# A change to a kernel

A Trainium2 kernel in Tile. Each change is traced through the code before it is run; then its result is given, and at the end why.

## The inputs

From the reference program:

~~~python
D_MODEL = 1024
BATCH = 1
SEQ = 1024
DEPTH = 2
HEAD_DIM = 64
N_HEADS_TOTAL = D_MODEL // HEAD_DIM
N_MEM_HEADS = 4
N_MIX_HEADS = N_HEADS_TOTAL - N_MEM_HEADS
D_MIX = N_MIX_HEADS * HEAD_DIM
D_MEMQ = N_MEM_HEADS * HEAD_DIM
MEM_TOKENS = 256
D_FF = 2816
CONV_WIDTH = 3
ROPE_THETA = 10000.0
Q_BLOCK = 128
DILATED_BRANCHES = ((128, 1), (512, 4), (2048, 16))
N_MIXERS = 2
N_A_LAYERS = (DEPTH + 1) // 2
N_B_LAYERS = DEPTH // 2
FOX_IN = 3 * D_MIX + N_MIX_HEADS + D_MEMQ
DIL_IN = 3 * D_MIX + D_MEMQ
NORM_EPS = 1e-6
NEG = -1e30
kernel_name = 'hybrid_fox_dilated_memory_convffn'
_drawn_inputs = setup_inputs
def setup_inputs(seed: int = 0) -> dict:
    key = jax.random.key(seed)
    ks = jax.random.split(key, 16)
    f32 = jnp.float32
    nrm = lambda k, shape, scale: jax.random.normal(k, shape, f32) * scale
    forget_bias_init = 3.0
    return {
        'x': nrm(ks[0], (BATCH, SEQ, D_MODEL), 1.0),
        'mem': nrm(ks[1], (BATCH, MEM_TOKENS, D_MODEL), 1.0),
        'norm_mix': 1.0 + nrm(ks[2], (DEPTH, D_MODEL), 0.1),
        'norm_mem': 1.0 + nrm(ks[3], (DEPTH, D_MODEL), 0.1),
        'norm_ffn': 1.0 + nrm(ks[4], (DEPTH, D_MODEL), 0.1),
        'w_in_fox': nrm(ks[5], (N_A_LAYERS, D_MODEL, FOX_IN), D_MODEL ** -0.5),
        'b_forget': forget_bias_init + nrm(ks[6], (N_A_LAYERS, N_MIX_HEADS), 0.5),
        'w_in_dil': nrm(ks[7], (N_B_LAYERS, D_MODEL, DIL_IN), D_MODEL ** -0.5),
        'w_mem_kv': nrm(ks[8], (DEPTH, D_MODEL, 2 * D_MEMQ), D_MODEL ** -0.5),
        'w_out': nrm(ks[9], (DEPTH, D_MODEL, D_MODEL), D_MODEL ** -0.5),
        'w_up': nrm(ks[10], (DEPTH, D_MODEL, 2 * D_FF), D_MODEL ** -0.5),
        'conv_w': nrm(ks[11], (DEPTH, CONV_WIDTH, 2 * D_FF), CONV_WIDTH ** -0.5),
        'conv_b': nrm(ks[12], (DEPTH, 2 * D_FF), 0.02),
        'w_down': nrm(ks[13], (DEPTH, D_FF, D_MODEL), D_FF ** -0.5),
        'norm_final': 1.0 + nrm(ks[14], (D_MODEL,), 0.1),
    }
def setup_inputs(seed=0):
    import zlib
    import numpy as np
    out = dict(_drawn_inputs(seed))
    spreads = {}
    factors = {'norm_mem': 4.923, 'conv_b': 2.773}
    for name, (base, spread) in spreads.items():
        noise = np.random.default_rng([zlib.crc32(name.encode()), seed]).standard_normal(out[name].shape)
        drawn = base * np.exp(spread * noise) if base else spread * noise
        out[name] = __import__('jax').numpy.asarray(drawn.astype(out[name].dtype))
    for name, factor in factors.items():
        out[name] = (out[name] * factor).astype(out[name].dtype)
    return out
~~~

## The kernel

This version passes the check below.

~~~python
import itertools
import concourse.bass as bass
from concourse import mybir
from concourse._compat import with_exitstack
F32 = mybir.dt.float32
R32 = mybir.dt.float32r
BF16 = mybir.dt.bfloat16
AF = mybir.ActivationFunctionType
ALU = mybir.AluOpType
AX = mybir.AxisListType
P = 128
T = 1024
KD = 8
NT = T // P
HT = 512
MT = 256
NMIX = 12
NPAIR = NMIX // 2
FFC = 22
GROUPS = [4, 4, 4, 4, 2, 4]
EPS = 1e-6
WC = 512
BIG = 3.0e38
@with_exitstack
def trunk(ctx, tc, a, out):
    nc = tc.nc
    sb = ctx.enter_context(tc.tile_pool(name="sb", bufs=1))
    pp = ctx.enter_context(tc.tile_pool(name="ps", bufs=1, space=bass.MemoryType.PSUM))
    dram = ctx.enter_context(tc.tile_pool(name="dram", bufs=1, space=bass.MemoryType.DRAM))
    def big(name, dt=R32):
        return sb.tile([P, 8, 2 * P], dt, tag="v", name=name, bufs=3)
    def qk(name, dt=R32):
        return sb.tile([P, T], dt, tag="qk", name=name, bufs=10)
    def ptt(name, shape, dt=R32):
        return sb.tile(shape, dt, tag="pt", name=name, bufs=6)
    def yt(name):
        return sb.tile([P, T], F32, tag="P", name=name, bufs=3)
    def tab(name):
        return sb.tile([P, T], F32, tag="tab", name=name, bufs=3)
    def sqt(name, dt=F32):
        return sb.tile([P, HT], dt, tag="sq", name=name, bufs=5)
    def small(name, w=4, tag="m", bufs=8):
        return sb.tile([P, w], F32, tag=tag, name=name, bufs=bufs)
    NB = {"s": 3, "p": 2, "tp": 2, "o": 1}
    def bank(tag, name="bk"):
        return pp.tile([P, HT], F32, tag=tag, name=name, bufs=NB[tag])
    def psp():
        return bank("p")
    rot = {}
    def bank_of(key, tags):
        rot[key] = rot.get(key, -1) + 1
        return bank(tags[rot[key] % len(tags)])
    ident = sb.tile([P, P], F32, name="ident")
    ones = sb.tile([P, P], F32, name="ones")
    identb = sb.tile([P, P], BF16, name="identb")
    trim = sb.tile([P, P], BF16, name="trim")
    gains = sb.tile([P, 7, KD], F32, name="gains")
    mhalf = sb.tile([P, 4], F32, name="mhalf")
    zero = sb.tile([P, MT], BF16, name="zero")
    nc.vector.memset(ones, 1.0)
    nc.vector.memset(mhalf, -0.5)
    nc.vector.memset(zero, 0.0)
    nc.scalar.dma_start(gains, a["gains"])
    nc.scalar.dma_start(ident, a["c_ident"])
    nc.scalar.dma_start(identb, a["c_identb"])
    nc.scalar.dma_start(trim, a["c_trim"])
    o_scr = [[dram.tile([P, T], F32, name=f"oscr{l}_{c}") for c in range(KD)] for l in range(2)]
    h_scr = [[dram.tile([P, HT], F32, name=f"hscr{c}_{h}") for h in range(2)] for c in range(KD)]
    c_scr = dram.tile([NMIX, T], F32, name="cscr")
    def move(dst, src):
        nc.sync.dma_start(dst.bitcast(F32) if dst.dtype == R32 else dst,
                          src.bitcast(F32) if src.dtype == R32 else src)
    def load_w(src, cols=1024):
        hi = sb.tile([P, 1024], R32, tag="whi", name="whi", bufs=3)
        lo = sb.tile([P, 1024], R32, tag="wlo", name="wlo", bufs=3)
        if len(src.shape) == 3:
            src = src.rearrange("p k n -> p (k n)")
        for c0 in range(0, cols, WC):
            w = slice(c0, min(cols, c0 + WC))
            n = w.stop - w.start
            raw = sb.tile([P, WC], F32, tag="wraw", name="wraw", bufs=4)
            nc.sync.dma_start(raw[:, :n], src[:, w])
            nc.scalar.copy(hi[:, w], raw[:, :n])
            nc.gpsimd.tensor_tensor(lo[:, w], raw[:, :n], hi[:, w].bitcast(F32), op=ALU.subtract)
        return hi, lo
    def x_tiles(half):
        return (sb.tile([P, KD, HT], R32, tag=f"xh{half}", name=f"xh{half}"),
                sb.tile([P, KD, HT], R32, tag=f"xl{half}", name=f"xl{half}"))
    def norm_rb(acc, psum, n=4):
        return list(norm_stages(acc, psum, n))[-1]
    def norm_stages(acc, psum, n=4):
        st = psum()
        for t in range(n):
            nc.tensor.matmul(st[:, t:t + 1], lhsT=acc[:, t * P:(t + 1) * P], rhs=ones[:, 0:1], start=True, stop=True)
        ms = small("nms")
        nc.vector.tensor_scalar(ms[:, :n], st[:, :n], 1.0 / T, EPS, op0=ALU.mult, op1=ALU.add)
        rs = small("nrs")
        nc.gpsimd.tensor_tensor(rs[:, :n], ms[:, :n], mhalf[:, :n], op=ALU.pow)
        dg = sqt("dg").rearrange("p (n q) -> p n q", n=4)
        nc.vector.tensor_tensor(dg[:, :n, :], ident.unsqueeze(1).to_broadcast([P, n, P]),
                                rs[:, :n].unsqueeze(2).to_broadcast([P, n, P]), op=ALU.mult)
        yield None
        rb = psum()
        nc.tensor.matmul(rb[:, :n * P], lhsT=ones, rhs=dg[:, :n, :], start=True, stop=True)
        yield rb
    def square_acc(acc, h, first, sq=None):
        w = h.shape[-1]
        if first:
            nc.scalar.activation(acc[:, :w], h, AF.Square)
            return
        sq = (sq or sqt)("sq")
        nc.scalar.activation(sq[:, :w], h, AF.Square)
        nc.vector.tensor_tensor(acc[:, :w], acc[:, :w], sq[:, :w], op=ALU.add)
    def norm_split(h_k, rb, gi, hi, lo):
        for k in range(KD):
            w = h_k(k).shape[-1]
            xn = sqt("xn")
            nc.vector.scalar_tensor_tensor(xn[:, :w], h_k(k), gains[:, gi, k:k + 1], rb[:, :w],
                                           op0=ALU.mult, op1=ALU.mult)
            nc.scalar.copy(hi(k), xn[:, :w])
            eng = nc.gpsimd if k % 2 else nc.vector
            eng.tensor_tensor(lo(k), xn[:, :w], hi(k).bitcast(F32), op=ALU.subtract)
    def mm3g(ps, whi, wlo, xhi, xlo, nk, cost=0):
        for k in range(nk):
            nc.tensor.matmul(ps, lhsT=whi(k), rhs=xhi(k), start=(k == 0), stop=False)
            nc.tensor.matmul(ps, lhsT=whi(k), rhs=xlo(k), start=False, stop=False)
            nc.tensor.matmul(ps, lhsT=wlo(k), rhs=xhi(k), start=False, stop=(k == nk - 1))
            yield 3 * cost
    def run(g):
        for _ in g:
            pass
    def mm3(*args):
        run(mm3g(*args))
    def cols(w, n=P):
        return lambda k: w[:, k * n:(k + 1) * n]
    def put_v(dst, ps):
        s = ps.rearrange("p (h d) -> p h d", h=2)
        f = dst.rearrange("p h (s d) -> p (h s) d", s=2)
        dh = f[:, 0::3, :]
        nc.scalar.copy(dh, s)
        nc.vector.tensor_tensor(f[:, 1:3, :], s, dh.bitcast(F32), op=ALU.subtract)
    X = [None, None]
    O = {}
    H = {}
    PART = {}
    KORD = list(range(NPAIR - 2)) + [NPAIR, NPAIR + 1, NPAIR - 2, NPAIR - 1]
    def h_tiles(half):
        if half == 0:
            t = [big("h0", F32).rearrange("p a b -> p (a b)").rearrange("p (n t) -> p n t", n=4) for _ in range(2)]
            H[0] = lambda n: t[n // 4][:, n % 4, :]
        else:
            t = big("h1", F32).rearrange("p a b -> p (a b)").rearrange("p (n t) -> p n t", n=4)
            u = [yt("h1").rearrange("p (n t) -> p n t", n=2) for _ in range(2)]
            H[1] = lambda n: t[:, n, :] if n < 4 else u[n // 2 - 2][:, n % 2, :]
    def load_h(l, n, half, dst=None):
        nc.sync.dma_start((dst or H[half])(n), a["xT"][:, n, half * HT:half * HT + HT] if l == 0 else h_scr[n][half])
    def load_o(l, half, cs):
        if (l, half) not in O:
            O[l, half] = x_tiles(half)
        oh, ol = O[l, half]
        for c in cs:
            raw = sqt("oraw")
            nc.sync.dma_start(raw, o_scr[l][c][:, half * HT:half * HT + HT])
            nc.scalar.copy(oh[:, c, :], raw)
            nc.gpsimd.tensor_tensor(ol[:, c, :], raw, oh[:, c, :].bitcast(F32), op=ALU.subtract)
    def residual(ps, n, half, src=None):
        nc.vector.tensor_tensor(H[half](n), (src or H[half])(n), ps, op=ALU.add)
    def x_split(half, rb, gi):
        X[half] = x_tiles(half)
        xh, xl = X[half]
        norm_split(H[half], rb, gi, lambda k: xh[:, k, :], lambda k: xl[:, k, :])
    def out_final(l, half, acc, psum):
        oh, ol = O[l, half]
        c = NPAIR - 1
        hi, lo = load_w(a["wol"][l])
        for n in range(KD):
            ps = psum(n)
            mm3(ps, lambda k: cols(hi)(n), lambda k: cols(lo)(n), lambda k: oh[:, c, :], lambda k: ol[:, c, :], 1)
            residual(ps, n, half, PART[l] if half else None)
            square_acc(acc, H[half](n), n == 0)
            yield n
    def attention_phase(l):
        with tc.manual_schedule(engines={mybir.EngineType.PE}):
            if l == 0:
                z = small("z", NT * NMIX, "z", 1).rearrange("p (t h) -> p t h", t=NT)
                bfb = small("bfb", NMIX, "bfb", 1)
                nc.scalar.dma_start(bfb, a["bf"])
            vts = {}
            def proj_v(g):
                wf = (l == 0 and g == 0)
                n = 268 if wf else 256
                kb = 3 if wf else 4
                hl, tiles = [], []
                def half_of(half):
                    if half == 0:
                        if wf:
                            hl.extend(load_w(a["wvf"][:, 3 * i:min(3 * i + 3, KD), :], cols=n * min(3, KD - 3 * i))
                                      for i in range(3))
                        else:
                            hl.extend(load_w(a[f"wv{l}"][g, i]) for i in range(2))
                        tiles.extend(big("vt").rearrange("p t (h d) -> p t h d", h=2) for _ in range(2))
                        vts[2 * g], vts[2 * g + 1] = tiles
                    xh, xl = X[half]
                    for tt in range(4):
                        t = 4 * half + tt
                        ts_ = slice(tt * P, tt * P + P)
                        ps = psp()
                        yield from mm3g(ps[:, :n], lambda k: xh[:, k, ts_], lambda k: xl[:, k, ts_],
                                        lambda k: hl[k // kb][0][:, (k % kb) * n:(k % kb) * n + n],
                                        lambda k: hl[k // kb][1][:, (k % kb) * n:(k % kb) * n + n], KD, 113)
                        if wf:
                            nc.vector.tensor_tensor(z[:, t, :], ps[:, 256:268], bfb, op=ALU.add)
                        for pr in range(2):
                            put_v(tiles[pr][:, t, :, :], ps[:, pr * P:(pr + 1) * P])
                return half_of(0), half_of(1)
            def proj_fm(hl, half, rope):
                hi, lo = hl
                hs = slice(half * HT, half * HT + HT)
                xh, xl = X[half]
                ps = psp()
                yield from mm3g(ps, cols(hi), cols(lo), lambda k: xh[:, k, :], lambda k: xl[:, k, :], KD, 216)
                if not rope:
                    return ps, nc.vector
                q, qs = sqt("ropeq"), sqt("ropeqs")
                for b in range(4):
                    nc.scalar.copy(qs[32 * b:32 * b + 32, :], ps[32 * (b ^ 1):32 * (b ^ 1) + 32, :])
                nc.vector.tensor_tensor(q, ps, ropec[:, hs], op=ALU.mult)
                nc.gpsimd.tensor_tensor(qs, qs, ropes[:, hs], op=ALU.mult)
                nc.vector.tensor_tensor(q, q, qs, op=ALU.add)
                return q, nc.gpsimd
            def proj_q(wi, half, dst, rope):
                if half == 0:
                    dst["w" + str(wi)] = load_w(a[f"wq{l}"][wi])
                    dst["q"] = qk("qa"), qk("qb")
                src, eng = yield from proj_fm(dst["w" + str(wi)], half, rope)
                hs = slice(half * HT, half * HT + HT)
                for i, t in enumerate(dst["q"]):
                    r, o = slice(64 * i, 64 * i + 64), slice(64 - 64 * i, 128 - 64 * i)
                    nc.scalar.copy(t[r, hs], src[r, :])
                    eng.tensor_tensor(t[o, hs], src[r, :], t[r, hs].bitcast(F32), op=ALU.subtract)
            def proj_k(wi, half, dst, rope):
                if half == 0:
                    dst["w" + str(wi)] = load_w(a[f"wq{l}"][wi])
                    dst["k"], dst["kl"] = (qk("ka"), qk("kb")), qk("kl")
                src, eng = yield from proj_fm(dst["w" + str(wi)], half, rope)
                hs = slice(half * HT, half * HT + HT)
                for i, t in enumerate(dst["k"]):
                    r, o = slice(64 * i, 64 * i + 64), slice(64 - 64 * i, 128 - 64 * i)
                    nc.scalar.copy(t[r, hs], src[r, :])
                    move(t[o, hs], t[r, hs])
                    eng.tensor_tensor(dst["kl"][r, hs], src[r, :], t[r, hs].bitcast(F32), op=ALU.subtract)
            ops = {p: {} for p in range(NPAIR)}
            def proj_qk(p, half):
                yield from proj_q(2 + 2 * p, half, ops[p], l == 1)
                yield from proj_k(3 + 2 * p, half, ops[p], l == 1)
            def scores(y, m, qst, q2, kst, k2, i, nk, bias, tri):
                qs = slice(i * P, (i + 1) * P)
                npc = (nk + HT - 1) // HT
                for pc in range(npc):
                    c0, c1 = pc * HT, min(nk, pc * HT + HT)
                    s = bank("s")
                    mask = tri and pc == npc - 1
                    sw = s[:, :c1 - c0]
                    nc.tensor.matmul(sw, lhsT=qst[:, qs], rhs=kst[:, c0:c1], start=True, stop=False)
                    nc.tensor.matmul(sw, lhsT=q2[:, qs], rhs=k2[:, c0:c1], start=False, stop=not mask)
                    if mask:
                        nc.tensor.matmul(s[:, c1 - c0 - P:c1 - c0], lhsT=identb, rhs=trim, start=False, stop=True)
                    nc.vector.tensor_tensor_reduce(
                        out=y[:, c0:c1], in0=sw, in1=bias(c0, c1), scale=-0.125,
                        scalar=BIG if pc == 0 else m[:, pc - 1:pc],
                        op0=ALU.add, op1=ALU.min, accum_out=m[:, pc:pc + 1])
                nc.scalar.activation(y[:, :nk], y[:, :nk], AF.Exp, bias=m[:, npc - 1:npc], scale=-1.0,
                                     accum_out=m[:, 2:3])
                nc.vector.reciprocal(m[:, 3:4], m[:, 2:3])
                nc.vector.tensor_scalar(y[:, :nk], y[:, :nk], m[:, 3:4], None, op0=ALU.mult)
            def transpose_p(y, j0, nj, ph, pl):
                tp = bank("tp").rearrange("p (j q) -> p j q", j=4)
                for jj in range(nj):
                    j = j0 + jj
                    nc.tensor.transpose(tp[:, jj, :], y[:, j * P:(j + 1) * P], ident)
                nc.scalar.copy(ph, tp[:, :nj, :])
                nc.vector.tensor_tensor(pl, tp[:, :nj, :], ph.bitcast(F32), op=ALU.subtract)
            def fold(o, odd, c, half):
                rows = slice(64, 128) if odd else slice(0, 64)
                other = slice(0, 64) if odd else slice(64, 128)
                t = sqt("fold")
                nc.scalar.copy(t[rows, :], o[other, :])
                nc.vector.tensor_tensor(t[rows, :], o[rows, :], t[rows, :], op=ALU.add)
                if c == NPAIR - 1:
                    oh, ol = O[l, half]
                    nc.scalar.copy(oh[rows, c, :], t[rows, :])
                    nc.vector.tensor_tensor(ol[rows, c, :], t[rows, :], oh[rows, c, :].bitcast(F32), op=ALU.subtract)
                    return
                nc.sync.dma_start(o_scr[l][c][rows, half * HT:half * HT + HT], t[rows, :])
            def new_m():
                return small("m")
            def mem_kv(kms, vm):
                mh = [ptt(f"mh{i}", [P, 4, MT]) for i in range(2)]
                ml = [ptt(f"ml{i}", [P, 4, MT]) for i in range(2)]
                macc = sqt("macc")
                mT = [yt(f"mT{i}").rearrange("p (k t) -> p k t", k=4) for i in range(2)]
                for i in range(2):
                    nc.sync.dma_start(mT[i], a["memT"][:, 4 * i:4 * i + 4, :])
                for k in range(KD):
                    square_acc(macc, mT[k // 4][:, k % 4, :], k == 0)
                rb = norm_rb(macc, psp, 2)
                mhk, mlk = (lambda k: mh[k // 4][:, k % 4, :]), (lambda k: ml[k // 4][:, k % 4, :])
                norm_split(lambda k: mT[k // 4][:, k % 4, :], rb, 3 * l + 1, mhk, mlk)
                for c in range(2):
                    hi, lo = load_w(a["wkm"][l, c])
                    ps = psp()
                    mm3(ps[:, :MT], cols(hi), cols(lo), mhk, mlk, KD)
                    t = sqt("kmn", R32).rearrange("p (x t) -> p x t", x=2)
                    nc.scalar.copy(t[:, 0, :], ps[:, :MT])
                    nc.vector.tensor_tensor(t[:, 1, :], ps[:, :MT], t[:, 0, :].bitcast(F32), op=ALU.subtract)
                    for half in range(2):
                        src = t[half * 64:half * 64 + 64, :, :]
                        move(kms[c][0:64, :, half, :], src)
                        move(kms[c][64:128, :, half, :], src)
                hl = [load_w(a["wvm"][l, i]) for i in range(2)]
                for t in range(2):
                    ps = psp()
                    ts_ = slice(t * P, (t + 1) * P)
                    mm3(ps[:, :256], lambda k: mhk(k)[:, ts_], lambda k: mlk(k)[:, ts_],
                        lambda k: cols(hl[k // 4][0], 256)(k % 4), lambda k: cols(hl[k // 4][1], 256)(k % 4), KD)
                    for pr in range(2):
                        put_v(vm[:, t, 2 * pr:2 * pr + 2, :], ps[:, pr * P:(pr + 1) * P])
            def x_norm(half):
                hs = slice(half * HT, half * HT + HT)
                acc = sqt("xacc")
                xs = []
                for k in range(0, KD, 2):
                    t = yt("xT") if half and k < 4 else ptt("xT", [P, T], F32)
                    t = t.rearrange("p (k t) -> p k t", k=2)
                    xs.append(t)
                    for kk in range(2):
                        nc.sync.dma_start(t[:, kk, :], a["xT"][:, k + kk, hs])
                        square_acc(acc, t[:, kk, :], k + kk == 0,
                                   lambda name: sb.tile([P, HT], F32, tag="v", name=name, bufs=3))
                rb = norm_rb(acc, psp)
                X[half] = x_tiles(half)
                xh, xl = X[half]
                norm_split(lambda k: xs[k // 2][:, k % 2, :], rb, 0, lambda k: xh[:, k, :], lambda k: xl[:, k, :])
            def mem_attn(qms, kms, vm):
                st = {}
                seq = [(c, hh, i) for c in range(2) for hh in range(2) for i in range(NT)]
                D = 2
                for s in range(len(seq) + D + 1):
                    if s < len(seq):
                        c, hh, i = seq[s]
                        y, m = sqt("ym"), new_m()
                        q, km = qms[c][hh], kms[c]
                        scores(y, m, q, q, km[:, 0, hh, :], km[:, 1, hh, :], i, MT, lambda c0, c1: zero, False)
                        st[s] = y
                    b = s - D - 1
                    if b >= 0 and seq[b][2] % 2 == 1:
                        c, hh, i = seq[b]
                        if i % 4 == 1:
                            st["o"] = bank("o")
                        q0 = (i // 2 % 2) * MT
                        pt = st.pop(("pt", b // 2))
                        for j in range(2):
                            for x in range(2):
                                nc.tensor.matmul(st["o"][:, q0:q0 + MT], lhsT=vm[:, j, 2 * c + hh, :],
                                                 rhs=pt[:, x, j, :], start=(j == 0 and x == 0), stop=(j == 1 and x == 1))
                        if i % 4 == 3:
                            fold(st["o"], hh == 1, NPAIR + c, i // 4)
                    b = s - D
                    if 0 <= b < len(seq):
                        i = seq[b][2]
                        if i % 2 == 0:
                            st["pt", b // 2] = ptt("ptm", [P, 2, 2, MT])
                        pt = st["pt", b // 2]
                        iw = slice((i % 2) * P, (i % 2 + 1) * P)
                        transpose_p(st.pop(b), 0, 2, pt[:, 0, :, iw], pt[:, 1, :, iw])
                    yield 0
            def early_o(half):
                load_o(l, half, KORD[:-2])
                return
                yield
            def out_part(half):
                load_o(l, half, KORD[-2:-1])
                oh, ol = O[l, half]
                if half == 0:
                    h_tiles(0)
                    dst = H[0]
                else:
                    hp = [qk("hp", F32).rearrange("p (n t) -> p n t", n=2) for _ in range(4)]
                    dst = PART[l] = lambda n: hp[n // 2][:, n % 2, :]
                for n in range(KD):
                    load_h(l, n, half, dst)
                for n in range(KD):
                    hi, lo = load_w(a["wo"][l, n])
                    ps = psp()
                    yield from mm3g(ps, lambda k: cols(hi)(KORD[k]), lambda k: cols(lo)(KORD[k]),
                                    lambda k: oh[:, KORD[k], :], lambda k: ol[:, KORD[k], :], KD - 1, 216)
                    nc.vector.tensor_tensor(dst(n), dst(n), ps, op=ALU.add)
            def out_last():
                acc = sqt("acc")
                for n in out_final(l, 0, acc, lambda n: psp()):
                    yield 648
                g = norm_stages(acc, psp)
                while True:
                    yield None
                    rb = next(g)
                    if rb is not None:
                        break
                x_split(0, rb, 3 * l + 2)
            def forget():
                cu = yt("cu")
                nc.scalar.dma_start(cu, a["c_cum"])
                w = NT * NMIX
                zf = z.rearrange("p t h -> p (t h)")
                e = [sqt(f"fz{i}")[:, :w] for i in range(4)]
                nc.vector.scalar_tensor_tensor(e[0], zf, -1.0, zf, op0=ALU.mult, op1=ALU.max)
                nc.scalar.activation(e[0], e[0], AF.Exp, scale=-1.0)
                nc.vector.tensor_scalar(e[1], e[0], 1.0, None, op0=ALU.add)
                nc.vector.tensor_scalar(e[2], e[1], -1.0, None, op0=ALU.add)
                nc.vector.tensor_tensor(e[0], e[0], e[2], op=ALU.subtract)
                nc.vector.reciprocal(e[2], e[1])
                nc.vector.tensor_tensor(e[0], e[0], e[2], op=ALU.mult)
                nc.scalar.activation(e[1], e[1], AF.Ln)
                nc.vector.tensor_tensor(e[0], e[0], e[1], op=ALU.add)
                lf = e[3]
                nc.vector.scalar_tensor_tensor(lf, zf, 0.0, e[0], op0=ALU.min, op1=ALU.subtract)
                yield None
                crow = yt("crow")
                for half in range(2):
                    ps = psp()
                    nt = 4 * half + 4
                    for t in range(nt):
                        c0 = max(t * P - half * HT, 0)
                        g0 = half * HT + c0 - t * P
                        nc.tensor.matmul(ps[:NMIX, c0:HT], lhsT=lf[:, t * NMIX:(t + 1) * NMIX],
                                         rhs=cu[:, g0:g0 + HT - c0], start=(t == 0), stop=(t == nt - 1))
                    nc.scalar.copy(crow[:NMIX, half * HT:half * HT + HT], ps[:NMIX, :])
                nc.sync.dma_start(c_scr, crow[:NMIX, :])
            class Fill:
                def __init__(self):
                    self.q, self.now, self.credit, self.rate = [], 0, 0.0, 0.0
                def add(self, gen, cst, dl, early=-1000, name=None):
                    self.q.append([gen, cst, dl, early, name])
                def at(self, now):
                    self.now, cum, self.rate = now, 0.0, 0.0
                    for it in self.q:
                        if it[3] > now:
                            break
                        cum += it[1]
                        self.rate = max(self.rate, cum / max(it[2] - now, 0.5))
                    self.credit = min(self.credit, 0.0)
                def go(self, frac):
                    self.credit += self.rate * frac
                    while self.credit > 0 and self.q and self.q[0][3] <= self.now:
                        self.step()
                def step(self):
                    cst = next(self.q[0][0], None)
                    if cst is None:
                        self.q.pop(0)
                    else:
                        self.credit -= cst
                        self.q[0][1] -= cst
                def need(self, name):
                    while any(it[4] == name for it in self.q):
                        self.step()
                def drain(self):
                    while self.q:
                        self.step()
            qmd = [{}, {}]
            for half in range(2):
                if l == 0:
                    x_norm(half)
                for c in range(2):
                    run(proj_q(c, half, qmd[c], False))
            qms = [d["q"] for d in qmd]
            vk = big("vk").rearrange("p a b -> p (a b)")
            kms = [k.rearrange("p (x h t) -> p x h t", x=2, h=2) for k in (vk[:, T:], qk("km"))]
            vm = vk[:, :T].rearrange("p (t h d) -> p t h d", t=2, h=4)
            mem_kv(kms, vm)
            if l == 1:
                ropec, ropes, toep = tab("ropec"), tab("ropes"), tab("toep")
                nc.sync.dma_start(ropec, a["c_ropec"])
                nc.sync.dma_start(ropes, a["c_ropes"])
                nc.sync.dma_start(toep, a["c_toep"])
            fill = Fill()
            QK, V, OP = 48 * 216, 96 * 113, 168 * 216
            v0 = proj_v(0)
            if l == 0:
                f = forget()
                fill.add(v0[0], V, 0)
                fill.add(v0[1], V, 0)
                fill.add(f, 0, 0)
                fill.add(proj_qk(0, 0), QK, 0)
                fill.add(f, 0, 0)
                fill.add(proj_qk(0, 1), QK, 0)
            else:
                fill.add(proj_qk(0, 0), QK, 0)
                fill.add(proj_qk(0, 1), QK, 0)
                fill.add(v0[0], V, 0)
                fill.add(v0[1], V, 6, name=("vb", 0))
            for s, _ in enumerate(mem_attn(qms, kms, vm)):
                fill.at(s - 32 - 3)
                fill.go(1.0)
            while len(fill.q) > l:
                fill.step()
            for p in range(1, NPAIR):
                g = p // 2
                v = proj_v(g) if p % 2 == 0 else None
                fill.add(proj_qk(p, 0), QK, 16 * p - (1.5, 2.5)[l], 16 * p - 16, ("a", p))
                fill.add(proj_qk(p, 1), QK, 16 * p + (2.5, 1.5)[l], 16 * p - 16, ("b", p))
                if p == NPAIR - 1:
                    fill.q.insert(-1, [early_o(0), 0, 200, -1000, None])
                if v:
                    fill.add(v[0], V, 16 * p + 2, 16 * p - 13, ("va", p))
                    fill.add(v[1], V, 16 * p + 6, 16 * p - 13, ("vb", p))
            fill.add(early_o(1), 0, 200)
            fill.add(out_part(0), OP, 94, 83, "o0")
            fill.add(out_part(1), OP, 104, 84, "o1")
            seq = [(p, hh, i) for p in range(NPAIR) for hh in range(2) for i in range(NT)]
            st = {}
            D = 2
            def emit_s(s):
                p, hh, i = seq[s]
                qst, kst, kl = ops[p]["q"], ops[p]["k"], ops[p]["kl"]
                if i == 0 and l == 0:
                    cb = tab("cb")
                    nc.sync.dma_start(cb, c_scr[2 * p + hh:2 * p + hh + 1, :].to_broadcast([P, T]))
                    st["cb"] = cb
                if l == 0:
                    cb = st["cb"]
                    bias = lambda c0, c1: cb[:, c0:c1]
                else:
                    bias = lambda c0, c1: toep[:, (7 - i) * P + c0:(7 - i) * P + c1]
                y, m = yt("y"), new_m()
                rows = slice(64 * hh, 64 * hh + 64)
                scores(y, m, qst[hh], qst[hh][rows, :], kst[hh], kl[rows, :], i, (i + 1) * P, bias, l == 0)
                st["y", s] = y
            def emit_t(s):
                p, hh, i = seq[s]
                y = st.pop(("y", s))
                iw = slice((i % 2) * P, (i % 2 + 1) * P)
                for jb in range(i // 4 + 1):
                    key = ("pt", s // 2, jb)
                    if key not in st:
                        st[key] = (ptt("pth", [P, 4, MT]), ptt("ptl", [P, 4, MT]))
                    ph, pl = st[key]
                    nj = min(4, i + 1 - 4 * jb)
                    transpose_p(y, 4 * jb, nj, ph[:, :nj, iw], pl[:, :nj, iw])
            def emit_pv(s):
                p, hh, i = seq[s]
                qq = i // 2
                if qq % 2 == 0:
                    st["o"] = bank("o")
                o = st["o"]
                q0 = (qq % 2) * MT
                for j in range(i + 1):
                    off = P if j == i else 0
                    for x in range(2):
                        nc.tensor.matmul(o[:, q0 + off:q0 + MT], lhsT=vts[p][:, j, hh, :],
                                         rhs=st["pt", s // 2, j // 4][x][:, j % 4, off:MT],
                                         start=(j == 0 and x == 0), stop=(j == i and x == 1))
                if qq % 2 == 1:
                    fold(o, hh == 1, p, qq // 2)
            last = out_last()
            LAST = len(seq) - 5 + D + 1
            for s in range(len(seq) + D + 1):
                if s < len(seq):
                    p, i = s // 16, s % 16
                    if i in (0, 4):
                        fill.need(("ab"[i // 4], p))
                    fill.at(s)
                    emit_s(s)
                else:
                    fill.at(s)
                b = s - D - 1
                if b % 2 == 1:
                    fill.go(.6)
                    if b >= 0:
                        if b % 16 in (1, 5):
                            fill.need(("v" + "ab"[b % 16 // 4], b // 16))
                        emit_pv(b)
                    if s == LAST:
                        fill.need("o0")
                        while next(last, None) is not None:
                            fill.step()
                    fill.go(.1)
                else:
                    fill.go(.5)
                if 0 <= s - D < len(seq):
                    emit_t(s - D)
                if s in (LAST + 2, LAST + 3):
                    next(last, None)
                fill.go(0.30 if b % 2 == 1 else 0.50)
            fill.drain()
    def ffn_phase(l):
        UP = ["s", "tp", "s", "tp", "s"]
        DN = ["p", "p", "o"]
        ALL = ["p", "p", "o", "s", "tp", "s", "tp", "s"]
        cw = small("cw", 2 * FFC * 4, "cw", 1).rearrange("p (c j) -> p c j", j=4)
        nc.sync.dma_start(cw, a["cw"][:, l])
        def normed(half, acc, gi):
            x_split(half, norm_rb(acc, psp), gi)
        h_tiles(1)
        acc = sqt("acc")
        run(out_final(l, 1, acc, lambda n: bank_of("all", ALL)))
        normed(1, acc, 3 * l + 2)
        up_st = {}
        def up_half(ci, half):
            if half == 0:
                t = tab("gate") if ci % 2 else qk("val", F32)
                up_st[ci] = load_w(a["wu"][l, ci]) + (t, small("edge", 2, "edge", 4))
            hi, lo, t, e = up_st[ci]
            w = lambda i: cw[:, ci, i:i + 1]
            ps = bank_of("up", UP)
            xh, xl = X[half]
            mm3(ps, cols(hi), cols(lo), lambda k: xh[:, k, :], lambda k: xl[:, k, :], KD)
            o = half * HT
            nc.scalar.activation(t[:, o:o + HT], ps, AF.Identity, bias=w(3), scale=w(2))
            for d in (1, 2):
                nc.vector.scalar_tensor_tensor(t[:, o + d:o + HT], ps[:, :HT - d], w(2 - d), t[:, o + d:o + HT],
                                               op0=ALU.mult, op1=ALU.add)
            if half == 0:
                nc.vector.tensor_copy(e, ps[:, HT - 2:])
            else:
                for d in (1, 2):
                    nc.vector.scalar_tensor_tensor(t[:, o:o + d], e[:, 2 - d:], w(2 - d), t[:, o:o + d],
                                                   op0=ALU.mult, op1=ALU.add)
        def gate(j):
            v, g = up_st.pop(2 * j)[2], up_st.pop(2 * j + 1)[2]
            nc.scalar.activation(g, g, AF.Silu)
            nc.gpsimd.tensor_tensor(v, v, g, op=ALU.mult)
            gh = qk("gh")
            gl = ptt("gl", [P, T])
            nc.scalar.copy(gh, v)
            nc.vector.tensor_tensor(gl, v, gh.bitcast(F32), op=ALU.subtract)
            return gh, gl
        def up(j):
            todo = [(2 * j + s, half) for s in range(2) for half in range(2)]
            if j == 0:
                todo = [(0, 0), (1, 0), (2, 0), (0, 1), (1, 1)]
            elif j == 1:
                todo = [(2, 1), (3, 0), (3, 1)]
            for ci, half in todo:
                up_half(ci, half)
            return gate(j)
        base = [sum(GROUPS[:i]) for i in range(len(GROUPS))]
        def down(gi, gt, last):
            G = GROUPS[gi]
            nb = 8 // G
            ws = {}
            def w_of(n, half):
                b = n // nb
                if (b, half) not in ws:
                    ws[b, half] = load_w(a["wd"][l, base[gi] + b])
                hi, lo = ws[b, half]
                o0 = (n % nb) * G
                return (lambda k: cols(hi)(o0 + k)), (lambda k: cols(lo)(o0 + k))
            def one(n, half):
                hs = slice(half * HT, half * HT + HT)
                ps = bank_of("all", ALL) if last else bank_of("dn", DN)
                whi, wlo = w_of(n, half if last else 0)
                mm3(ps, whi, wlo, lambda k: gt[k][0][:, hs], lambda k: gt[k][1][:, hs], G)
                residual(ps, n, half)
            if not last:
                for n in range(KD):
                    for half in range(2):
                        one(n, half)
                return
            for half in range(2):
                hs = slice(half * HT, half * HT + HT)
                acc = sqt("acc")
                for n in range(KD):
                    one(n, half)
                    square_acc(acc, H[half](n), n == 0)
                    if l == 0:
                        nc.sync.dma_start(h_scr[n][half], H[half](n))
                if l == 0:
                    normed(half, acc, 3)
                    continue
                rb = norm_rb(acc, psp)
                for k in range(KD):
                    nc.vector.scalar_tensor_tensor(H[half](k), H[half](k), gains[:, 6, k:k + 1], rb,
                                                   op0=ALU.mult, op1=ALU.mult)
                    nc.sync.dma_start(out[:, k, hs], H[half](k))
        gts, j = [], 0
        for gi, G in enumerate(GROUPS):
            gts.append([])
            for x in range(G):
                gts[gi].append(up(j))
                j += 1
                if gi and x == (G - 1 if gi == len(GROUPS) - 1 else 0):
                    down(gi - 1, gts[gi - 1], False)
        down(len(GROUPS) - 1, gts[-1], True)
    for l in range(2):
        attention_phase(l)
        ffn_phase(l)
def _layouts(i):
    import ml_dtypes
    import numpy as np
    f = {k: np.asarray(v) for k, v in i.items()}
    c = lambda v: np.ascontiguousarray(v)
    def fm(w, n):
        return w.reshape(KD, P, n, P).transpose(2, 1, 0, 3).reshape(n, P, KD * P)
    def nat(w):
        n = w.shape[1]
        return w.reshape(2, 4, P, n).transpose(0, 2, 1, 3).reshape(2, P, 4 * n)
    r = {}
    r["xT"] = c(f["x"][0].T.reshape(KD, P, T).transpose(1, 0, 2))
    r["memT"] = c(f["mem"][0].T.reshape(KD, P, MT).transpose(1, 0, 2))
    for l, w in ((0, f["w_in_fox"][0]), (1, f["w_in_dil"][0])):
        q, k, v, qm = w[:, 0:768], w[:, 768:1536], w[:, 1536:2304], w[:, -256:]
        qc, kc, mc = fm(q, 6), fm(k, 6), fm(qm, 2)
        r[f"wq{l}"] = c(np.concatenate([mc] + [x[p:p + 1] for p in range(6) for x in (qc, kc)], 0))
        r[f"wv{l}"] = c(np.stack([nat(v[:, g * 256:(g + 1) * 256]) for g in range(3)], 0))
        if l == 0:
            wvf = np.concatenate([v[:, :256], w[:, 2304:2316]], 1)
            r["wvf"] = c(wvf.reshape(KD, P, 268).transpose(1, 0, 2))
    r["bf"] = c(np.broadcast_to(f["b_forget"][0][None, :], (P, NMIX)))
    kv = f["w_mem_kv"]
    r["wkm"] = c(np.stack([fm(kv[l][:, :256], 2) for l in range(2)], 0))
    r["wvm"] = c(np.stack([nat(kv[l][:, 256:]) for l in range(2)], 0))
    r["wo"] = c(np.stack([fm(f["w_out"][l], 8) for l in range(2)], 0))
    lp = NPAIR - 1
    r["wol"] = c(f["w_out"][:, lp * P:(lp + 1) * P, :])
    wu = np.stack([fm(f["w_up"][l], 2 * FFC) for l in range(2)], 0)
    r["wu"] = c(wu.reshape(2, 2, FFC, P, KD * P).transpose(0, 2, 1, 3, 4).reshape(2, 2 * FFC, P, KD * P))
    wd = []
    for l in range(2):
        w, base, row = f["w_down"][l], 0, []
        for G in GROUPS:
            nb = 8 // G
            blk = w[base * P:(base + G) * P].reshape(G, P, 8 // nb, nb, P).transpose(2, 1, 3, 0, 4)
            row.append(blk.reshape(8 // nb, P, KD * P))
            base += G
        wd.append(np.concatenate(row, 0))
    r["wd"] = c(np.stack(wd, 0))
    cwb = np.concatenate([f["conv_w"], f["conv_b"][:, None, :]], 1)
    r["cw"] = c(cwb.reshape(2, 4, 2, FFC, P).transpose(4, 0, 3, 2, 1).reshape(P, 2, 2 * FFC, 4))
    gs = [f["norm_mix"][0], f["norm_mem"][0], f["norm_ffn"][0], f["norm_mix"][1], f["norm_mem"][1], f["norm_ffn"][1],
          f["norm_final"]]
    r["gains"] = c(np.stack(gs, 0).reshape(7, KD, P).transpose(2, 0, 1))
    r["c_ident"] = np.eye(P, dtype=np.float32)
    r["c_identb"] = np.eye(P).astype(ml_dtypes.bfloat16)
    qi, ki = np.arange(P)[:, None], np.arange(P)[None, :]
    r["c_trim"] = np.where(ki > qi, -1e30, 0.0).astype(ml_dtypes.bfloat16)
    r["c_cum"] = np.where(np.arange(T)[None, :] >= qi, -8.0, 0.0).astype(np.float32)
    inv = (np.float32(1.0) / np.power(np.float32(10000.0), np.arange(0, 64, 2, dtype=np.float32) / np.float32(64)))
    ang = np.arange(T, dtype=np.float32)[:, None] * inv.astype(np.float32)[None, :]
    cs, sn = np.cos(ang).astype(np.float32).T, np.sin(ang).astype(np.float32).T
    r["c_ropec"] = c(np.concatenate([cs] * 4, 0))
    r["c_ropes"] = c(np.concatenate([-sn, sn, -sn, sn], 0))
    d = ((7 - np.arange(8))[None, :, None] * P + qi[:, :, None] - np.arange(P)[None, None, :]).reshape(P, T)
    n = np.zeros(d.shape)
    for win, dil in ((128, 1), (512, 4), (2048, 16)):
        n += (d >= 0) & (d % dil == 0) & (d <= win)
    r["c_toep"] = np.where(n > 0, 8.0 * np.log(np.maximum(n, 1)), -1e30).astype(np.float32)
    return r
def kernel(**inputs):
    import numpy as np
    import concourse.bacc as bacc
    import concourse.tile as tile
    from concourse.bass_utils import run_bass_kernel_spmd
    nc = bacc.Bacc("TRN2", target_bir_lowering=False, num_devices=1, dynamic_dma_scratch_size=1024)
    arrays, args = {}, {}
    for name, v in _layouts(inputs).items():
        arrays[f"in_{name}"] = v
        args[name] = nc.dram_tensor(f"in_{name}", v.shape, mybir.dt.from_np(v.dtype), kind="ExternalInput").ap()
    out = nc.dram_tensor("out_0", (P, KD, T), F32, kind="ExternalOutput").ap()
    with tile.TileContext(nc) as tc:
        trunk(tc, args, out)
    r = run_bass_kernel_spmd(nc, [arrays], core_ids=[0])
    got = r.results[0]["out_0"]
    return np.ascontiguousarray(got.transpose(1, 0, 2).reshape(T, T).T)[None]
~~~

## The check

Each version is built for the chip and then run in the instruction-level simulator with its race detector on. The run must end, and the outputs must be finite and agree with the reference within bounds. A version can fail by a data race, a semaphore race, a deadlock, NaN or inf, wrong values, a read of memory that it has not written, or a refusal by the build. The simulator fills memory that was never written with NaN and refuses most reads of bytes that still belong to an earlier tile. Tile gives a tile its slot at its first write; tiles of one tag take their slots in the order in which the code first writes them, while other ready work may be reordered; a deadlock over slots is found when the kernel is built.

## Change 1, to the kernel above

~~~diff
--- before.py
+++ after.py
@@ -34,11 +34,11 @@
     def ptt(name, shape, dt=R32):
         return sb.tile(shape, dt, tag="pt", name=name, bufs=6)
     def yt(name):
-        return sb.tile([P, T], F32, tag="P", name=name, bufs=3)
+        return sb.tile([P, T], F32, tag="P", name=name, bufs=4)
     def tab(name):
         return sb.tile([P, T], F32, tag="tab", name=name, bufs=3)
     def sqt(name, dt=F32):
-        return sb.tile([P, HT], dt, tag="sq", name=name, bufs=5)
+        return sb.tile([P, HT], dt, tag="sq", name=name, bufs=3)
     def small(name, w=4, tag="m", bufs=8):
         return sb.tile([P, w], F32, tag=tag, name=name, bufs=bufs)
     NB = {"s": 3, "p": 2, "tp": 2, "o": 1}
@@ -344,7 +344,7 @@
             def mem_attn(qms, kms, vm):
                 st = {}
                 seq = [(c, hh, i) for c in range(2) for hh in range(2) for i in range(NT)]
-                D = 2
+                D = 3
                 for s in range(len(seq) + D + 1):
                     if s < len(seq):
                         c, hh, i = seq[s]
@@ -517,7 +517,7 @@
             fill.add(out_part(1), OP, 104, 84, "o1")
             seq = [(p, hh, i) for p in range(NPAIR) for hh in range(2) for i in range(NT)]
             st = {}
-            D = 2
+            D = 3
             def emit_s(s):
                 p, hh, i = seq[s]
                 qst, kst, kl = ops[p]["q"], ops[p]["k"], ops[p]["kl"]
~~~

### Trace

1. The hunks, in order.
 - Tag "P" (`yt`, [128,1024] F32, 4 KiB per partition) goes from 3 to 4 slots.
 - Tag "sq" (`sqt`, [128,512] F32, 2 KiB) goes from 5 to 3 slots.
 - `D` in `mem_attn` goes from 2 to 3, which touches "sq" (`ym`), "m", "pt" and banks "s", "tp", "o".
 - `D` in the self-attention loop goes from 2 to 3, which touches "P" (`y`), "pt" and the same banks.

2. Space: "P" gains 4096 bytes per partition and "sq" loses 2 × 2048 = 4096. The net is zero, and no operand changes shape or engine.

3. `mem_attn` alone. Step s emits scores(s), then PV and perhaps `fold` for b = s-4, then the transposes of s-3. Before `y(3)` is written, y0, y1 and y2 hold all three slots. Does step 3 block? `y(3)` is written by the vector reduce, which waits for transposes(0). On PE these follow only the scores(3) matmuls, which need an "s" bank (three exist, and reduce(0) has freed one). PE proceeds, y0 is freed and y3 gets its slot.

4. A `fold` at step f, still with no other "sq" user. First-write order is y(f), fold, y(f+1). y(f) takes the slot freed by transposes(f-3) in step f. The fold takes the one freed by transposes(f-2) in step f+1, where b is even and no PV stands before it. The next PV with `i % 4 == 1` is at f+2 and needs the single "o" bank (`"o": 1`), which the fold has read by then. This runs, but depends on three free-turning slots.

5. Other "sq" users inside that loop at l = 0: `e = [sqt(f"fz{i}")[:, :w] for i in range(4)]` in `forget`. Do four tiles fit three slots? `lf = e[3]` is first written after the last reads of e[1] and e[2], so by itself it fits. `lf` then stays live until the matmuls after `yield None`, in the second `fill.add(f, 0, 0)`, behind all of `proj_qk(0, 0)`.

6. When does this happen? V = 10848 and QK = 10368, so the queue totals 42432. At s = 0, `fill.at(-35)` gives a rate of 42432/35 ≈ 1212 per step, which stays about constant. Both V halves cost 21696, about 17.9 steps, so `forget` part one falls at s = 17 or 18. `proj_qk(0, 0)` takes about 8.6 steps more, so the matmuls that release `lf` come near s = 26. Folds fall at s = 7, 11, 15, 19, 23.

7. Take part one after step 17. y15, y16 and y17 hold the slots. First-write order is e0, e1, e2, lf, y18, y19, fold(19), y20. e0 waits for transposes(15) in step 18, e1 for transposes(16) in step 19, e2 for transposes(17) in step 20. Meanwhile scores 18, 19 and 20 fill three "s" banks unreduced, which PE can still do. PV in step 19 (b = 15) continues a bank opened in step 17, so it runs.

8. After e2 the chain finishes: `lf` takes one slot, y18 and y19 the other two. fold(19) is next and needs a slot. `lf` is held until about step 26 and y18 until transposes(18) in step 21. In step 21, PE order is scores(21), PV for b = 17 with `st["o"] = bank("o")`, then transposes(18). b = 17 has i = 1, so PV opens a new "o" tile, whose only bank is held until fold(19) reads it.

9. The cycle: PV(17) waits for fold(19) to read "o"; fold(19) waits for a "sq" slot; that slot waits for transposes(18) or the `lf` matmuls; both stand behind PV(17) on PE. Could reordering open it? `with tc.manual_schedule(engines={mybir.EngineType.PE})` keeps PE in code order, and first writes of one tag keep code order, so vector and scalar freedom does not help.

10. If part one falls after step 18 instead: e2 needs transposes(18), again behind PV(17) in step 21. fold(19) comes after y19, which comes after e2. The same cycle closes, so the rounding of the fill rate does not matter.

11. Self-attention with D = 3: "P" holds y(s-3) to y(s), which is four slots. b = s-4 keeps pairs on odd b, and `LAST` moves with D. Nothing fails there earlier, and l = 0 `mem_attn` comes before it.

12. Weighing: space closes, and data ordering stays with the framework. The slot cycle between "sq", "o" and PE order holds on every schedule, and a cycle over slots is found at build time. The forecast is a deadlock in the first layer's memory attention, around step 21.

Verdict before the run: it deadlocks (chance of passing: 4 in 100).

### Result

The version deadlocked.

~~~text
DeadlockException: Deadlock detected!
Tile cw_17674 (needed by I-17675, InstDMACopy from kernel.py::599) is waiting for a slot of tag 'cw' (without tag= or offset=, a tile's tag is its name) of pool 'sb' (bufs=1); all of that tag's slots are held by cw_6428.
Tile whi_1784 (needed by I-1788, InstTensorCopy from kernel.py::83) is waiting for a slot of tag 'whi' (without tag= or offset=, a tile's tag is its name) of pool 'sb' (bufs=3); all of that tag's slots are held by whi_1234, whi_1360, whi_1688.
Tile wraw_2409 (needed by I-2410, InstDMACopy from kernel.py::82) is waiting for a slot of tag 'wraw' (without tag= or offset=, a tile's tag is its name) of pool 'sb' (bufs=4); all of that tag's slots are held by wraw_1786, wraw_1790, wraw_2285, wraw_2289.
Tile fold_1280 (needed by I-1281, InstTensorCopy from kernel.py::287) is waiting for a slot of tag 'sq' of pool 'sb' (bufs=3); all of that tag's slots are held by fz3_1223, ym_1250, ym_1267.
Tile bk_1325 (needed by I-1326, InstMatmult from kernel.py::364) is waiting for a slot of tag 'o' of pool 'ps' (bufs=1); all of that tag's slots are held by bk_1193.
If the tiles on a line above must be live at the same time, raise bufs= for their tag or give some of them another tag.
  line 768, in kernel: with tile.TileContext(nc) as tc:
~~~

## Trying a fix

Steps 7 to 9 found this fault: `fold_1280` waits for "sq", held by `fz3_1223`, `ym_1250` and `ym_1267`, and `bk_1325` waits for `bk_1193` in "o". A repair can move `forget` off the slots that `ym` and `fold` share. Tag "P" is largely idle there.

~~~diff
--- before.py
+++ after.py
@@ -412,5 +412,5 @@
                 w = NT * NMIX
                 zf = z.rearrange("p t h -> p (t h)")
-                e = [sqt(f"fz{i}")[:, :w] for i in range(4)]
+                e = [yt(f"fz{i}")[:, :w] for i in range(4)]
                 nc.vector.scalar_tensor_tensor(e[0], zf, -1.0, zf, op0=ALU.mult, op1=ALU.max)
                 nc.scalar.activation(e[0], e[0], AF.Exp, scale=-1.0)
~~~

In "P", `cu` plus e[0] to e[2] fill four slots; `lf` follows the last reads of e[1] and e[2], and `crow` finds freed slots. No PE work is awaited. The three "sq" slots then serve `ym` and `fold` as in step 4, and space stays equal. The main risk is layer 1, where `ropeq` and `ropeqs` join that loop; each pair waits for transposes and is then freed without PE. Shifted PV steps are a smaller risk. Chance of passing: 82 in 100.

The patched version passed the check.

The run confirms that moving the four `fz` tiles to "P" cures the deadlock and keeps all hunks; the patched version was not run on a chip. It gives up only spare "P" slots in `forget`. "No PE work is awaited" holds for slots only: `e[0]` reads `zf`, which comes from `proj_v` matmuls. In layer 1 `ropeq` and `ropeqs` still share the three "sq" slots; no run tested that hunk alone.

## Why change 1 failed

The rule comes from the code plus the message: where PE work frees the slot that a tile needs, it must stand on PE before any PE work that waits for that tile. For a fold in step f with `lf` live, the slot needs transposes(f-1), issued in step f-1+D; the opener stands in step f+2 before that step's transposes. With three slots, D = 3 is too late. Before the change D = 2 and five slots protected these lines.

On a chip. The build stops while the instructions are being ordered, so no program exists and nothing reaches a chip.

The trace in hindsight. Steps 8 and 9 decided it, and the message shows the holders and waiters they predict.

Step 6 left "s = 17 or 18" open. A held `fz3_1223` with two later `ym` fits step 7's case and not step 10's, where the chain never reaches `lf`. That the fold is exactly fold(19) is likely; the message does not name the step. The patched version takes all four `fz` tiles out of "sq", so it removes step 10's case as well.

To carry over. When a pipeline depth grows or a shared tag's slots shrink, list every tile of that tag in first-write order, including one held across a generator's `yield`. Then check that a PE instruction that frees the needed slot precedes, in the fixed PE order, any PE instruction that waits for the tile's work, here the one waiting for the single PSUM bank.
